# A change to a kernel

A Trainium2 kernel in Tile. Each change is traced through the code before it is run; then its result is given, and at the end why.

## The inputs

From the reference program:

~~~python
D_MODEL = 2048
BATCH = 1
SEQ = 256
DEPTH = 1
CHUNK = 64
N_MEM = 256
RET_WIDTH = D_MODEL // 2
RET_HEADS = 8
RET_HEAD_DIM = RET_WIDTH // RET_HEADS
LRU_WIDTH = D_MODEL - RET_WIDTH
LRU_BLOCKS = 8
LRU_BLOCK_DIM = LRU_WIDTH // LRU_BLOCKS
CONV_WIDTH = 4
LRU_C = 8.0
IN_COLS = 4 * RET_WIDTH + 2 * LRU_WIDTH
XATTN_HEADS = 4
XATTN_HEAD_DIM = D_MODEL // XATTN_HEADS
PEER_HEADS = 8
PEER_N_KEYS = 128
PEER_N_EXPERTS = PEER_N_KEYS * PEER_N_KEYS
PEER_QUERY_DIM = 256
PEER_HALF = PEER_QUERY_DIM // 2
PEER_TOPK = 16
PEER_BLOCK = 128
ROPE_BASE = 10000.0
NORM_EPS = 1e-6
GN_EPS = 1e-5
kernel_name = 'hybrid_retention_rglru_peer_layer'
_drawn_inputs = setup_inputs
def setup_inputs(seed: int = 0) -> dict:
    key = jax.random.key(seed)
    ks = jax.random.split(key, 32)
    f32 = jnp.float32
    L = DEPTH
    def nrm(k, shape, scale):
        return scale * jax.random.normal(k, shape, f32)
    def gain(k, shape):
        return 1.0 + 0.02 * jax.random.normal(k, shape, f32)
    lru_a = jax.random.uniform(ks[10], (L, LRU_WIDTH), f32, 0.9, 0.999)
    return {
        'x': jax.random.normal(ks[0], (BATCH, SEQ, D_MODEL), f32),
        'mem': jax.random.normal(ks[1], (BATCH, N_MEM, D_MODEL), f32),
        'mix_norm_g': gain(ks[2], (L, D_MODEL)),
        'w_in': nrm(ks[3], (L, D_MODEL, IN_COLS), D_MODEL ** -0.5),
        'ret_gn_g': gain(ks[4], (L, RET_WIDTH)),
        'conv_w': nrm(ks[5], (L, CONV_WIDTH, LRU_WIDTH), CONV_WIDTH ** -0.5),
        'conv_b': nrm(ks[6], (L, LRU_WIDTH), 0.01),
        'w_rg': nrm(ks[7], (L, LRU_BLOCKS, LRU_BLOCK_DIM, LRU_BLOCK_DIM), LRU_BLOCK_DIM ** -0.5),
        'b_rg': nrm(ks[8], (L, LRU_BLOCKS, LRU_BLOCK_DIM), 0.01),
        'w_ig': nrm(ks[9], (L, LRU_BLOCKS, LRU_BLOCK_DIM, LRU_BLOCK_DIM), LRU_BLOCK_DIM ** -0.5),
        'b_ig': nrm(ks[11], (L, LRU_BLOCKS, LRU_BLOCK_DIM), 0.01),
        'lru_lambda': jnp.log(lru_a) - jnp.log1p(-lru_a),
        'lru_norm_g': gain(ks[12], (L, LRU_WIDTH)),
        'w_out': nrm(ks[13], (L, D_MODEL, D_MODEL), D_MODEL ** -0.5),
        'xattn_norm_g': gain(ks[14], (L, D_MODEL)),
        'mem_norm_g': gain(ks[15], (L, D_MODEL)),
        'w_xq': nrm(ks[16], (L, D_MODEL, D_MODEL), D_MODEL ** -0.5),
        'w_xk': nrm(ks[17], (L, D_MODEL, D_MODEL), D_MODEL ** -0.5),
        'w_xv': nrm(ks[18], (L, D_MODEL, D_MODEL), D_MODEL ** -0.5),
        'w_xo': nrm(ks[19], (L, D_MODEL, D_MODEL), D_MODEL ** -0.5),
        'ffn_norm_g': gain(ks[20], (L, D_MODEL)),
        'peer_w_q': nrm(ks[21], (L, D_MODEL, PEER_HEADS * PEER_QUERY_DIM), D_MODEL ** -0.5),
        'peer_sub_keys': nrm(ks[22], (L, PEER_HEADS, 2, PEER_N_KEYS, PEER_HALF), PEER_HALF ** -0.5),
        'peer_u': nrm(ks[23], (L, PEER_N_EXPERTS, D_MODEL), D_MODEL ** -0.5),
        'peer_v': nrm(ks[24], (L, PEER_N_EXPERTS, D_MODEL), 0.25),
        'final_norm_g': gain(ks[25], (D_MODEL,)),
    }
def setup_inputs(seed=0):
    import zlib
    import numpy as np
    out = dict(_drawn_inputs(seed))
    spreads = {}
    factors = {'ret_gn_g': 5.348,
     'b_rg': 8.0,
     'b_ig': 8.0,
     'lru_norm_g': 3.709,
     'xattn_norm_g': 8.0,
     'mem_norm_g': 8.0,
     'ffn_norm_g': 30.352,
     'final_norm_g': 7.402}
    for name, (base, spread) in spreads.items():
        noise = np.random.default_rng([zlib.crc32(name.encode()), seed]).standard_normal(out[name].shape)
        drawn = base * np.exp(spread * noise) if base else spread * noise
        out[name] = __import__('jax').numpy.asarray(drawn.astype(out[name].dtype))
    for name, factor in factors.items():
        out[name] = (out[name] * factor).astype(out[name].dtype)
    return out
~~~

## The kernel

This version passes the check below. Parts that the changes do not touch are left out, as marked.

~~~python
from contextlib import ExitStack
import numpy as np
import concourse.bass as bass
import concourse.tile as tile
from concourse import mybir
from concourse._compat import with_exitstack
F32 = mybir.dt.float32
F32R = mybir.dt.float32r
I32 = mybir.dt.int32
U32 = mybir.dt.uint32
AF = mybir.ActivationFunctionType
ALU = mybir.AluOpType
AX = mybir.AxisListType
P = 128
D = 2048
KB = D // P
T = 256
TT = T // P
HD = 8
XH = 4
NQ = 4
QC = 32
EPS = 1e-6
GN_EPS = 1e-5
S_MIX, S_MEM, S_XAT, S_FFN = 0, 16, 32, 48
S_GN, S_CONV, S_CB, S_BR, S_BI, S_LAM, S_LG = 64, 72, 104, 112, 120, 128, 136
S_COLS = 144
RA, RB, RC = 1.1, 2.35, 1.125
RL = 1.4
RD = 96
RS = P - RD
NS = RS * P
NCH = RD // 8
BASE = 35
NSEL = 48
OVK = NSEL - BASE
LEAD = 6
CUT = 2
EARLY = 3
ROW, LOW, TOP = 0x1FFF, 0xFFFFF, 0x3FF00000
AHEAD = 3
ENGINES = None
class Weave:
    def __init__(self):
        self.sides = []
        self.credit = 0.0
        self.rate = 1.0
    def add(self, gen):
        self.sides.append(gen)
    def pump(self, n=1.0):
        self.credit = min(self.credit + n, 3.0)
        while self.credit > 0 and self.sides:
            try:
                self.credit -= next(self.sides[0]) or 0.5
            except StopIteration:
                self.sides.pop(0)
    def drain(self):
        while self.sides:
            self.credit = 1.0
            self.pump(1)
        self.credit = 0.0
@with_exitstack
def hybrid_layer_kernel(ctx: ExitStack, tc: tile.TileContext, a: dict, out: bass.AP, dbg=None):
    nc = tc.nc
    V, A, G, PE = nc.vector, nc.scalar, nc.gpsimd, nc.tensor
    cp = ctx.enter_context(tc.tile_pool(name="cp", bufs=1))
    ws = ctx.enter_context(tc.tile_pool(name="ws", bufs=1))
    b8 = ctx.enter_context(tc.tile_pool(name="b8", bufs=2))
    rp = ctx.enter_context(tc.tile_pool(name="rp", bufs=1))
    ps = ctx.enter_context(tc.tile_pool(name="ps", bufs=2, space=bass.MemoryType.PSUM))
    dp = ctx.enter_context(tc.tile_pool(name="dp", bufs=1, space=bass.MemoryType.DRAM))
    psx = tc.tile_pool(name="psx", bufs=2, space=bass.MemoryType.PSUM)
    banks = [ps, ps, psx.__enter__(), psx]
    banks[3] = banks[2]
    ps2 = tc.tile_pool(name="ps2", bufs=4, space=bass.MemoryType.PSUM)
# ... lines 76 to 78 left out
    def big(name):
        return b32.tile([P, KB, 2 * T], F32R, tag="big", name=name)
    def bigx(name):
        return b8.tile([P, KB, 2 * T], F32R, tag="X", name=name, bufs=1)
    def slot(tag, shape, name, dt=F32):
        return b8.tile(shape, dt, tag=tag, name=name, bufs=3 if tag == "ms" else 2)
    def mm(name):
        banks.append(banks.pop(0))
        return banks[-1].tile([P, 512], F32, tag="mm", name=name)
    def sm(name):
        return ps2_.tile([P, 512], F32, tag="sm", name=name)
    ident = cp.tile([P, P], F32, name="ident")
    iota = cp.tile([P, P], F32, name="iota")
    ones = cp.tile([P, P], F32, name="ones")
    def raw_tile(src):
        t = ws.tile([P, 1024], F32, tag="raw", name="raw", bufs=4)
        nc.sync.dma_start(t, src)
        return t
    def split(raw, hi=None, lo=None):
        if hi is None:
            hi = ws.tile([P, 1024], F32R, tag="hi", name="hi", bufs=4)
            lo = ws.tile([P, 1024], F32R, tag="lo", name="lo", bufs=3)
        A.copy(hi, raw)
        V.tensor_tensor(lo, raw, hi.bitcast(F32), op=ALU.subtract)
        return hi, lo
    def w_mms(j, hi, lo, xt, pt):
        highs = [(0, 8 * j + k) for k in range(8)]
        lows = [(1, 8 * j + k) for k in range(8)]
        for part, kb in highs + lows if j == 0 else highs[:7] + lows + highs[7:]:
            ks = slice((kb - 8 * j) * P, (kb - 8 * j + 1) * P)
            if part == 0:
                PE.matmul(pt, hi[:, ks], xt[:, kb, :], start=(kb == 0), stop=(kb == KB - 1))
            else:
                PE.matmul(pt[:, :T], lo[:, ks], xt[:, kb, :T], start=False, stop=False)
    def whalf(j, src, xt, pt, raw=None):
        hi, lo = split(raw_tile(src) if raw is None else raw)
        w_mms(j, hi, lo, xt, pt)
        wv.pump(wv.rate)
    def wblock(srcs, xt, pt):
        for j, src in enumerate(srcs):
            whalf(j, src, xt, pt)
    def wpair(w, xt, dsts, mid):
        pts = [mm("wp0"), mm("wp1")]
        for i in range(2):
            whalf(0, w[i, 0], xt, pts[i])
        mid()
        for i in range(2):
            whalf(1, w[i, 1], xt, pts[i])
            fold(pts[i], dsts[i])
    def fold(pt, dst):
        t = tp.tile([P, T], F32, tag="t1", name="fold", bufs=5)
        A.copy(t, pt[:, T:])
        V.tensor_tensor(dst, pt[:, :T], t, op=ALU.add)
# ... lines 132 to 153 left out
    def rsqrt(dst, ss, n, scale, eps):
        tag = dict(tag="t1", bufs=5) if n == T else dict(tag=f"rq{n}", bufs=2)
        ms = tp.tile([P, n], F32, name="rq_m", **tag)
        V.tensor_scalar(ms, ss, scale, eps, op0=ALU.mult, op1=ALU.add)
        s = tp.tile([P, n], F32, name="rq_s", **tag)
        A.activation(s, ms, AF.Sqrt)
        V.reciprocal(dst, s)
        V.tensor_tensor(s, dst, dst, op=ALU.mult)
        V.tensor_tensor(s, s, ms, op=ALU.mult)
        V.tensor_scalar(s, s, -0.5, 1.5, op0=ALU.mult, op1=ALU.add)
        V.tensor_tensor(dst, dst, s, op=ALU.mult)
    def rms_rows(src, r, name):
        ss4 = cp.tile([P, TT, 2], F32, name=f"{name}_ss4")
        for tt in range(TT):
            for hf in range(2):
                t = raw_tile(src[tt, :, hf * 1024:(hf + 1) * 1024])
                A.activation(t, t, AF.Square, accum_out=ss4[:, tt, hf:hf + 1])
                yield 1.5
        ss = cp.tile([P, TT], F32, name=f"{name}_ss")
        V.tensor_tensor(ss, ss4[:, :, 0], ss4[:, :, 1], op=ALU.add)
        rsqrt(r, ss, TT, 1.0 / D, EPS)
        yield 2.0
    def bcast_row(r, dst):
        dg = tp.tile([P, TT, P], F32, tag="t1", name="diag", bufs=5)
        for tt in range(TT):
            V.tensor_scalar(dg[:, tt], ident, r[:, tt:tt + 1], None, op0=ALU.mult)
        yield 1.0
        pt = sm("bc")
        PE.matmul(pt[:, :T], ones, dg.rearrange("p a b -> p (a b)"), start=True, stop=True)
        V.tensor_copy(dst, pt[:, :T])
        yield 0.3
    def split_x(dst, kb0, src4):
        A.copy(dst[:, kb0:kb0 + 4, :T], src4)
        V.tensor_tensor(dst[:, kb0:kb0 + 4, T:], src4, dst[:, kb0:kb0 + 4, :T].bitcast(F32),
                        op=ALU.subtract)
    def split_gx(dst, kb0, src4, c0):
        for k in range(src4.shape[1]):
            kb = kb0 + k
            g = small[:, c0 + kb:c0 + kb + 1]
            A.activation(dst[:, kb, :T], src4[:, k], AF.Copy, scale=g)
            V.scalar_tensor_tensor(dst[:, kb, T:], src4[:, k], g, dst[:, kb, :T].bitcast(F32),
                                   op0=ALU.mult, op1=ALU.subtract)
    pw = tc.tile_pool(name="pw", bufs=2)
    b32 = pw.__enter__()
    pa = tc.tile_pool(name="pa", bufs=1)
    tp = pa.__enter__()
    small = tp.tile([P, S_COLS], F32, name="small")
# ... lines 201 to 203 left out
    def stage_x(q):
        t = (yb, gT)[q // 2][:, 4 * (q % 2):4 * (q % 2) + 4, :]
        nc.sync.dma_start(t, a["xT"][q].rearrange("p (k t) -> p k t", t=T))
        return t
    def col_block(w, i, xt, dst):
        pt = mm("wb")
        wblock([w[i, 0], w[i, 1]], xt, pt)
        fold(pt, dst)
# ... lines 212 to 214 left out
    rx = cp.tile([P, TT], F32, name="rx")
    rxb = tp.tile([P, T], F32, tag="rowb", name="rxb")
    def prep_x():
        yield from rms_rows(a["x"], rx, "rx")
        yield from bcast_row(rx, rxb)
    p01 = [mm("w0"), mm("w1")]
    warm0 = tp.tile([P, 16], F32, name="warm0")
# ... lines 222 to 226 left out
    def first_high(n):
        h4.append(ws.tile([P, 1024], F32R, tag="hi", name="hi", bufs=4))
        A.copy(h4[n], r4[n])
    def first_low(n):
        l4.append(ws.tile([P, 1024], F32R, tag="lo", name="lo", bufs=3))
        V.tensor_tensor(l4[n], r4[n], h4[n].bitcast(F32), op=ALU.subtract)
    def first_mms(part, kb):
        j, k = divmod(kb, 8)
        ks = slice(k * P, (k + 1) * P)
        for i in range(2):
            if part == 0:
                PE.matmul(p01[i], h4[2 * j + i][:, ks], xT[:, kb, :], start=(kb == 0), stop=(kb == KB - 1))
            else:
                PE.matmul(p01[i][:, :T], l4[2 * j + i][:, ks], xT[:, kb, :T], start=False, stop=False)
# ... lines 241 to 265 left out
    def lru():
        wv.rate = RL
        lam = tp.tile([P, 8], F32, name="lam")
        m = tp.tile([P, 8], F32, name="lam_m")
        e = tp.tile([P, 8], F32, name="lam_e")
        w = tp.tile([P, 8], F32, name="lam_w")
        x = tp.tile([P, 8], F32, tag="t1", name="lam_x", bufs=5)
        nc.sync.dma_start(x, a["small"][:, S_LAM:S_LAM + 8])
        V.tensor_scalar(m, x, -1.0, None, op0=ALU.mult)
        V.tensor_tensor(e, m, x, op=ALU.min)
        A.activation(e, e, AF.Exp)
        V.tensor_scalar(w, e, 1.0, None, op0=ALU.add)
        yield 0.8
        l = tp.tile([P, 8], F32, name="lam_l")
        z = tp.tile([P, 8], F32, name="lam_z")
        A.activation(l, w, AF.Ln)
        V.tensor_scalar(w, w, -1.0, None, op0=ALU.add)
        V.tensor_scalar(z, w, 0.0, None, op0=ALU.is_equal)
        V.tensor_tensor(w, w, z, op=ALU.add)
        V.reciprocal(w, w)
        V.tensor_tensor(w, w, l, op=ALU.mult)
        V.tensor_tensor(w, w, z, op=ALU.add)
        V.tensor_tensor(w, w, e, op=ALU.mult)
        V.tensor_scalar(m, x, 0.0, None, op0=ALU.min)
        V.tensor_tensor(lam, m, w, op=ALU.subtract)
        V.tensor_scalar(lam, lam, -4.0, None, op0=ALU.mult)
        yield 1.5
        lt = b32.tile([P, 4, 8, T], F32, tag="big", name="lt")
# ... lines 294 to 297 left out
        for g in range(9):
            if g < 8:
# ... lines 300 to 306 left out
                wr[g] = tp.tile([P, 2, P], F32, tag="t1", name="wri", bufs=5)
# ... lines 308 to 350 left out
        pt = sm("lss")
# ... lines 352 to 364 left out
    def lru_fin(g):
        split_x(cat["t"], 8 + g, lru_out[0][:, g:g + 4])
        wv.credit -= 1.2
    rm = cp.tile([P, TT], F32, name="rm")
    mem = {}
    def prep_mem():
        yield from rms_rows(a["mem"], rm, "rm")
        rmb = tp.tile([P, T], F32, tag="t1", name="rmb", bufs=5)
# ... lines 373 to 398 left out
    def retention():
        cs = tp.tile([P, TT, 2, 64], F32, tag="t1", name="cs", bufs=5)
        nc.sync.dma_start(cs, a["cs"])
        for t in (qt, kt):
            for tt in range(TT):
# ... lines 404 to 406 left out
                m1 = tp.tile([P, 8, 64], F32, tag="t2", name="ro1", bufs=4)
                m2 = tp.tile([P, 8, 64], F32, tag="t2", name="ro2", bufs=4)
                m3 = tp.tile([P, 8, 64], F32, tag="t2", name="ro3", bufs=4)
# ... lines 410 to 419 left out
        st = tp.tile([P, TT, HD, 6], F32, name="gn_st")
        mv = tp.tile([P, TT, HD, 2], F32, name="gn_mv")
        for h in range(HD):
            hs = slice(h * P, (h + 1) * P)
            md = tp.tile([P, 384], F32, tag="md", name="md")
# ... lines 425 to 429 left out
            qk = tp.tile([P, 2, T], F32, tag="t2", name="qk", bufs=4)
# ... lines 431 to 435 left out
            sT = tp.tile([P, 384], F32, tag="t2", name="sT", bufs=4)
# ... lines 437 to 448 left out
        vr = tp.tile([P, TT * HD], F32, name="gn_v")
        V.tensor_copy(vr, mv.rearrange("p a h c -> p (a h) c")[:, :, 1])
        rs = tp.tile([P, TT * HD], F32, name="gn_r")
# ... lines 452 to 487 left out
    pt = mm("wb")
# ... lines 489 to 491 left out
    kv = b32.tile([P, 2, KB, T], F32, tag="big", name="kv")
# ... lines 493 to 502 left out
    for tt in range(TT):
        nc.sync.dma_start(h[tt], a["x"][tt])
    def h_chunk(p2, n, ss, dst, g0):
        ns = slice(n * 512, (n + 1) * 512)
        for tt in range(TT):
# ... lines 508 to 523 left out
        for tt in range(TT):
            j = tp.tile([P, 512], F32, tag="t2", name="sqj", bufs=4)
            A.activation(j, h[tt][:, ns], AF.Square, accum_out=ss[:, tt, n:n + 1])
        yield 0.2
    def h_rms(ss, r, name):
        s2 = cp.tile([P, TT], F32, name=f"{name}_s2")
        V.tensor_reduce(s2, ss, axis=AX.X, op=ALU.add)
        rsqrt(r, s2, TT, 1.0 / D, EPS)
        yield 1.5
    ss1 = cp.tile([P, TT, 4], F32, name="ss1")
# ... lines 534 to 539 left out
    rsc = cp.tile([P, TT], F32, name="rsc")
    def prep_r1():
        r1 = cp.tile([P, TT], F32, name="r1")
        yield from h_rms(ss1, r1, "r1")
        V.tensor_scalar(rsc, r1, 512.0 ** -0.5, None, op0=ALU.mult)
    qx = [slot("ms", [P, 8, T], f"qx{i}") for i in range(2)]
    oT = big("oT")
    def attend(hd):
        pt = sm("xs")
        pm = tp.tile([P, TT, T], F32, tag="t2", name="xp", bufs=4)
        mx = tp.tile([P, TT], F32, tag="xm", name="xm", bufs=2)
        sm_ = tp.tile([P, TT], F32, tag="xsum", name="xsum", bufs=2)
        for tt in range(TT):
# ... lines 553 to 558 left out
        V.tensor_tensor(mx, mx, rsc, op=ALU.mult)
        V.tensor_scalar(mx, mx, -1.0, None, op0=ALU.mult)
        for tt in range(TT):
# ... lines 562 to 565 left out
        for tt in range(TT):
# ... lines 567 to 572 left out
        pT = tp.tile([P, TT, T], F32, tag="t2", name="xpT", bufs=4)
# ... lines 574 to 587 left out
    def mid_q():
        wv.drain()
        wv.add(prep_r1())
# ... lines 591 to 595 left out
    ss2 = cp.tile([P, TT, 4], F32, name="ss2")
# ... lines 597 to 600 left out
    r2 = cp.tile([P, TT], F32, name="r2")
    r2b = tp.tile([P, T], F32, tag="rowb", name="r2b")
    hd = dp.tile([TT, P, D], F32, name="hd")
    hn = dp.tile([T, D], F32, name="hn")
    qp = [slot("qs", [P, 8, T], f"qp{i}") for i in range(2)]
    xn = bigx("xn")
    kq = b32.tile([P, 8192], F32, tag="big", name="kq")
# ... lines 608 to 613 left out
    def normed():
        yield from h_rms(ss2, r2, "r2")
        for tt in range(TT):
# ... lines 617 to 619 left out
        for kb in range(0, KB + 2, 2):
            nxt = None
            if kb < KB:
                t = tp.tile([P, 2, T], F32, tag="t2", name="nrm", bufs=4)
# ... lines 624 to 635 left out
        for tt in range(TT):
# ... lines 637 to 639 left out
    def sub_scores(b):
        pt = sm("sub")
        for tt in range(TT):
            PE.matmul(pt[:, tt * P:(tt + 1) * P], qp[b // 8][:, b % 8, tt * P:(tt + 1) * P],
                      keys[:, b, :], start=True, stop=True)
        for tt in range(TT):
            A.activation(sub[tt][:, b, :], pt[:, tt * P:(tt + 1) * P], AF.Copy, scale=r2[:, tt:tt + 1])
        subs.add(b)
    def top16(src, vals, ids):
        for r in range(2):
            rs = slice(r * 8, r * 8 + 8)
            V.max(vals[:, rs], src)
            V.max_index(ids[:, rs], vals[:, rs], src)
            if r == 0:
                V.match_replace(src, vals[:, rs], src, -3.0e38)
    i1T, rT, gtT, key, work, sel, sel2, idx = ({} for _ in range(8))
    flag = cp.tile([P, TT], F32, name="flag")
    def route():
# ... lines 658 to 668 left out
        for tt in range(TT):
            for hh in range(8):
# ... lines 671 to 675 left out
                cand = rp.tile([P, 16, 16], F32, tag="cand", name="cand")
# ... lines 677 to 688 left out
            for c in range(2):
                for h0 in range(0, 8, 2):
                    hs = slice(h0, h0 + 2)
                    eq = rp.tile([P, 2, 16, 16], F32, tag="eq", name="eq")
# ... lines 693 to 704 left out
            rr = tp.tile([P, P], F32, tag="rr", name="rr")
            tmp = tp.tile([P, P], F32, tag="gj", name="gj")
# ... lines 707 to 713 left out
            trio = pgt.tile([P, 3, P], F32, tag=f"trio{tt}", name="trio")
            A.copy(trio, pt[:, :3 * P].rearrange("p (a b) -> p a b", a=3))
            i1T[tt], rT[tt], gtT[tt] = trio[:, 0], trio[:, 1], trio[:, 2]
            key[tt] = tp.tile([P, P], F32, tag=f"key{tt}", name="key")
            work[tt] = tp.tile([P, P], F32, tag=f"work{tt}", name="work")
            if tt == 0:
                jb = pgt.tile([P, P], F32, tag="jb", name="jb")
# ... lines 721 to 739 left out
    def pick(tt, b):
        for src, dst in ((key[tt], sel[tt]), (work[tt], sel2[tt])):
            V.max(dst[:, 8 * b:8 * b + 8], src)
            V.match_replace(src, dst[:, 8 * b:8 * b + 8], src, -1.0e9)
    def rows_of(tt, s):
        n = s.stop - s.start
        t = tp.tile([P, NSEL], F32, tag="gj", name="gj")[:, :n].bitcast(U32)
        a, b, ix = sel[tt][:, s].bitcast(U32), sel2[tt][:, s].bitcast(U32), idx[tt][:, s].bitcast(U32)
        V.tensor_scalar(t, a, 31, 14, op0=ALU.logical_shift_right, op1=ALU.logical_shift_left)
        V.tensor_scalar(ix, a, ROW, None, op0=ALU.bitwise_and)
        V.tensor_tensor(ix, ix, t, op=ALU.bitwise_or)
        V.tensor_scalar(t, a, 7, TOP, op0=ALU.logical_shift_left, op1=ALU.bitwise_and)
        V.tensor_scalar(b, b, LOW, None, op0=ALU.bitwise_and)
        V.tensor_tensor(b, b, t, op=ALU.bitwise_or)
        V.scalar_tensor_tensor(sel2[tt][:, s], sel[tt][:, s], 0.0, sel2[tt][:, s], op0=ALU.is_ge, op1=ALU.mult)
    fit = cp.tile([P, TT], F32, name="fit")
    spl, ov = {}, {}
    def compact():
        ct = pgt.tile([P, 5, TT], F32, tag="ct", name="ct")
        cnt, more, off, end, tok = (ct[:, n] for n in range(5))
        tri = rp.tile([P, P + 1], F32, tag="cand", name="tri")
        nc.sync.dma_start(tri, a["tri"])
        for tt in range(TT):
            sel[tt] = tp.tile([P, NSEL], F32, tag=f"sel{tt}", name="sel")
            sel2[tt] = tp.tile([P, NSEL], F32, tag=f"gts{tt}", name="sel2")
            idx[tt] = tp.tile([P, NSEL], I32, tag=f"idx{tt}", name="idx")
# ... lines 766 to 768 left out
            m8 = pgt.tile([P, OVK], F32, tag="m8", name="m8")
# ... lines 770 to 775 left out
            ov[tt] = pgt.tile([P, OVK], F32, tag=f"ov{tt}", name="ov")
            V.tensor_copy(ov[tt], idx[tt][:, BASE:])
            yield 1.4
        pt = sm("off")
# ... lines 780 to 782 left out
        V.tensor_tensor(end, off, cnt, op=ALU.add)
        V.tensor_scalar(fit, end, float(P), None, op0=ALU.is_le)
        V.tensor_tensor(cnt, fit, more, op=ALU.mult)
        V.tensor_tensor(fit, fit, cnt, op=ALU.subtract)
        V.tensor_scalar(flag, fit, -1.0, 1.0, op0=ALU.mult, op1=ALU.add)
        own = rp.tile([P, TT, P], F32, tag="eq", name="own")
        yield 0.8
        for tt in range(TT):
            cut = tp.tile([P, P], F32, tag="gj", name="cut")
# ... lines 792 to 796 left out
        spl["t"] = tp.tile([P, TT], F32, tag="spt", name="spt")
        spl["ti"] = tp.tile([P, TT], I32, tag="spti", name="spti")
        spl["i"] = tp.tile([P, TT], I32, tag="spi", name="spi")
        spl["g"] = tp.tile([P, 8], F32, tag="spg", name="spg")[:, :TT]
        for b in range(TT):
# ... lines 802 to 808 left out
            ls = pgt.tile([P, 2 * OVK + 2], F32, tag="ls", name="ls")
# ... lines 810 to 814 left out
            w1 = pgt.tile([P, 2], F32, tag="w1", name="w1")
            V.tensor_scalar(w1[:, 0:1], ls[:, 2 * OVK + 1:], -1.0, None, op0=ALU.mult)
            V.tensor_tensor(w1[:, 0:1], w1[:, 0:1], tri[:, P:], op=ALU.add)
            j1 = tp.tile([P, NSEL], F32, tag="gj", name="j1")
# ... lines 819 to 828 left out
    def turns(one, two):
        for x in one:
            yield x
            y = next(two, None)
            if y is not None:
                yield y
        yield from two
    ring = []
    acts = {}
    gd = dp.tile([NCH - 1, P, T // 16, 8, 16], F32, name="gd")
    def gbuild():
        prev = None
        gs = None
        for n in range(T // 4 + 1):
            nxt = None
            tt, t0 = divmod(4 * n, P)
            ss = slice(t0, t0 + 4)
            if n < T // 4:
                o1 = pgt.tile([P, 4, P], F32, tag="o1", name="o1", bufs=2)
                V.tensor_tensor(o1, iota[:, None, :].to_broadcast([P, 4, P]),
                                i1T[tt][:, ss, None].to_broadcast([P, 4, P]), op=ALU.is_equal)
                o2 = pgt.tile([P, 4, P], F32, tag="o2", name="o2", bufs=2)
                V.tensor_tensor(o2[:, :, :RD], iota[:, None, :RD].to_broadcast([P, 4, RD]),
                                rT[tt][:, ss, None].to_broadcast([P, 4, RD]), op=ALU.is_equal)
                for j in range(4):
                    A.activation(o2[:, j, :RD], o2[:, j, :RD], AF.Copy, scale=gtT[tt][:, t0 + j:t0 + j + 1])
                nxt = (o1, o2)
                yield 0.9
            if prev:
                o1, o2 = prev
                m = n - 1
                if m % 4 == 0:
                    gs = slot("qs", [P, NCH, 8, 16], "gs")
                pt = sm("G")
                for j in range(4):
                    PE.matmul(pt[:, :4 * RD].rearrange("p (c t) -> p c t", t=4)[:, :, j], o1[:, j, :],
                              o2[:, j, :RD], start=True, stop=True)
                g0 = 4 * (m % 4)
                (V.tensor_copy if m % 2 else A.copy)(
                    gs[:, :, :, g0:g0 + 4], pt[:, :4 * RD].rearrange("p (c x t) -> p c x t", t=4, x=8))
                if m % 4 == 3:
                    G.dma_start(gd[:, :, m // 4].rearrange("q p c t -> p q c t"), gs[:, 1:])
                    while "u0" not in done:
                        yield 3.0
                    av = acts[0][:, :, 4 * m - 12:4 * m + 4]
                    V.tensor_tensor(av, gs[:, 0], av, op=ALU.mult)
                yield 0.4
            prev = nxt
        done.add("gbuild")
    ahs, spare = {}, {}
    def u_chunk(i, blocks):
        act = acts[i] = tp.tile([P, 8, T], F32, tag="act", name=f"act{i}", bufs=LEAD)
        for c in blocks:
            pt = mm("U") if i or c else pt0
            if i or c:
                wblock([a["U"][8 * i + c, j] for j in range(2)], xn, pt)
            t = tp.tile([P, T], F32, tag="fold", name="foldu", bufs=2)
            A.copy(t, pt[:, T:])
            V.tensor_tensor(t, pt[:, :T], t, op=ALU.add)
            A.activation(act[:, c, :], t, AF.Gelu_apprx_tanh)
    def v_mms(ah, al, hi, lo, q, pts, first=True, last=True):
        for part in range(2):
            for tt, pt in pts:
                t_ = slice(tt * P, (tt + 1) * P)
                for k in range(2):
                    c = 2 * q + k
                    w = slice(k * 512, (k + 1) * 512)
                    if part == 0:
                        PE.matmul(pt, ah[:, c, t_], hi[:, w], start=(first and c == 0), stop=False)
                        PE.matmul(pt, al[:, c, t_], hi[:, w], start=False, stop=False)
                    else:
                        PE.matmul(pt, ah[:, c, t_], lo[:, w], start=False, stop=(last and c == 7))
    def v_unit(ah, al, i, dc):
        kept = dc < 3
        pts = acc[dc] if kept else (mm("V0"), mm("V1"))
        first, last = not kept or i == 0, not kept or i == NCH - 1
        late = i == NCH - 1
        for q in range(4):
            hi, lo = split(raw_tile(a["V"][i, dc, q]))
# ... lines 908 to 913 left out
        if last:
            ds = slice(dc * 512, (dc + 1) * 512)
            for tt in range(TT):
                V.tensor_tensor(hh[tt][:, ds], hh[tt][:, ds], pts[tt], op=ALU.add)
    def v_steps(i):
        for dc in (0, 3, 1, 2):
            kept = dc < 3
            box = []
            def products(hi, lo, q, dc=dc, kept=kept, box=box):
                if not box:
                    box.extend(acc[dc] if kept else (mm("V0"), mm("V1")))
                ah, al = ahs[i]
                v_mms(ah, al, hi, lo, q, list(enumerate(box)), not kept or i == 0, not kept)
            def added(dc=dc, kept=kept, box=box):
                if not kept:
                    ds = slice(dc * 512, (dc + 1) * 512)
                    for tt in range(TT):
                        V.tensor_tensor(hh[tt][:, ds], hh[tt][:, ds], box[tt], op=ALU.add)
            for q in range(4):
                yield (a["V"][i, dc, q], lambda hi, lo, q=q, f=products: f(hi, lo, q),
                       {1: [(None, added)]} if q == 3 else {})
    def u_steps(i):
        box = {}
        def products(hi, lo, c, j):
            if j == 0:
                box[c] = mm("U")
            w_mms(j, hi, lo, xn, box[c])
        def halved(c):
            box["t", c] = t = tp.tile([P, T], F32, tag="fold", name="foldu", bufs=2)
            A.copy(t, box[c][:, T:])
        def summed(c):
            t = box["t", c]
            V.tensor_tensor(t, box[c][:, :T], t, op=ALU.add)
        def curved(c):
            if i not in acts:
                acts[i] = tp.tile([P, 8, T], F32, tag="act", name=f"act{i}", bufs=LEAD)
            A.activation(acts[i][:, c, :], box["t", c], AF.Gelu_apprx_tanh)
        for c in range(8):
            for j in range(2):
                post = {}
                if j == 1:
                    post = {1: [(lambda c=c: halved(c), lambda c=c: summed(c))],
                            2: [(lambda c=c: curved(c), None)]}
                yield a["U"][8 * i + c, j], lambda hi, lo, c=c, j=j: products(hi, lo, c, j), post
    def prep_steps(i):
        box = []
        def gate(g, tt):
            av = acts[i][:, :, tt * P:(tt + 1) * P].rearrange("p c (b t) -> p c b t", t=16)
            V.tensor_tensor(av, g.rearrange("p (b c t) -> p c b t", c=8, t=16), av, op=ALU.mult)
        def rounded(k):
            if k == 0:
                if NCH - LEAD < i < NCH - 1:
                    if "x" not in spare:
                        spare["x"] = bigx("xe").rearrange("p a b -> p (a b)").rearrange(
                            "p (n c e t) -> p n c e t", n=2, c=2, e=8)
                    box.extend((spare["x"][:, i % 2, 0], spare["x"][:, i % 2, 1]))
                else:
                    box.append(tp.tile([P, 8, T], F32R, tag="ah", name="ah"))
                    box.append(tp.tile([P, 8, T], F32R, tag="al", name="al"))
                ahs[i] = box
            s = slice(4 * k, 4 * k + 4)
            A.copy(box[0][:, s], acts[i][:, s])
        def left(k):
            s = slice(4 * k, 4 * k + 4)
            V.tensor_tensor(box[1][:, s], acts[i][:, s], box[0][:, s].bitcast(F32), op=ALU.subtract)
        post = {2: [(lambda: rounded(0), None)], 4: [(lambda: rounded(1), lambda: left(0))],
                6: [(None, lambda: left(1))]}
        if i == 0:
            return [(None, None, post)]
        return [(gd[i - 1, :, 8 * tt:8 * tt + 8].rearrange("p b c t -> p (b c t)"),
                 lambda g, tt=tt: gate(g, tt), post if tt else {}) for tt in range(TT)]
    def woven(main, extra, first, apart):
        main, extra = list(main), list(extra)
        for n, e in enumerate(extra):
            main.insert(first + n * apart, ("G",) + e)
        return [m if m[0] == "G" else ("W",) + m for m in main]
    def run(steps):
        raws, his, los, later, taken = {}, {}, {}, {}, set()
        spot = [ws.tile([P, 1024], F32, tag="raw", name="raw", bufs=4) for _ in range(4)]
        spot += [pct.tile([P, 1024], F32, name=f"raw{n}") for n in (4, 5)]
        staged = {}
        for tag, ts in (("al", (4, 5)), ("ah", (7, 8))):
            pair = tp.tile([P, 2, 1024], F32, tag=tag, name="early")
            staged.update({t: pair[:, n] for n, t in enumerate(ts)})
        def load(t):
            if 0 <= t < len(steps) and t not in raws and t not in taken:
                taken.add(t)
                raws[t] = staged.get(t, spot[t % 6])
                nc.sync.dma_start(raws[t], steps[t][1])
        def high(t):
            if 0 <= t < len(steps) and steps[t][0] == "W":
                his[t] = ws.tile([P, 1024], F32R, tag="hi", name="hi", bufs=4)
                A.copy(his[t], raws[t])
        def low(t):
            if 0 <= t < len(steps):
                if steps[t][0] == "W":
                    los[t] = ws.tile([P, 1024], F32R, tag="lo", name="lo", bufs=3)
                    V.tensor_tensor(los[t], raws[t], his[t].bitcast(F32), op=ALU.subtract)
                else:
                    steps[t][2](raws[t])
                del raws[t]
        for t in (0, 1, 2, 3, 4, 5, 7, 8):
            load(t)
        for t in range(3):
            high(t)
        for t in range(2):
            low(t)
            load(t + 6)
        for t, step in enumerate(steps):
            if t == 8:
                for tt in range(TT):
                    nc.sync.dma_start(hh[tt], hd[tt])
            now = later.pop(t, [])
            for f, _ in now:
                if f:
                    f()
            high(t + 3)
            low(t + 2)
            load(t + 8)
            if step[0] == "W":
                step[2](his.pop(t), los.pop(t))
            for _, f in now:
                if f:
                    f()
            for n, fs in step[3].items():
                later.setdefault(t + n, []).extend(fs)
            if step[0] == "W":
                wv.pump(wv.rate)
        for t in sorted(later):
            for f in [x[0] for x in later[t]] + [x[1] for x in later[t]]:
                if f:
                    f()
    def rows(tab, tt, k):
        gat = ring[turn[0] % len(ring)]
        turn[0] += 1
        G.indirect_dma_start(gat, None, a[tab], bass.IndirectOffsetOnAxis(ap=idx[tt][:, k:k + 1], axis=0),
                             bounds_check=NS - 1, oob_is_err=False)
        return gat
    turn = [0]
    dots, coef = {}, {}
    def dot(tt, k0, n, k, gat):
        if k == 0:
            dots[tt, k0] = tp.tile([P, 8], F32, tag="dots", name="dots", bufs=3)
        V.scalar_tensor_tensor(gat, gat, 1.0, h[0], op0=ALU.mult, op1=ALU.mult,
                               accum_out=dots[tt, k0][:, k:k + 1])
        if k == n - 1:
            c = coef[tt, k0] = tp.tile([P, 8], F32, tag="coef", name="coef", bufs=3)
            A.activation(c[:, :n], dots[tt, k0][:, :n], AF.Gelu_apprx_tanh)
            V.tensor_tensor(c[:, :n], c[:, :n], sel2[tt][:, k0:k0 + n], op=ALU.mult)
    def axpy(tt, k0, n, k, gat):
        V.scalar_tensor_tensor(hh[tt], gat, coef[tt, k0][:, k:k + 1], hh[tt], op0=ALU.mult, op1=ALU.add)
    kept_h = [0]
    def hold(tt):
        if kept_h[0] != tt:
            kept_h[0] = tt
            G.dma_start(h[0], hn[tt * P:(tt + 1) * P, :])
# ... lines 1070 to 1107 left out
    def blocks_of(tt, k0, k1):
        return [(tt, k, min(8, k1 - k)) for k in range(k0, k1, 8)]
    def fetch(dst, src, n, ix):
        G.indirect_dma_start(dst, None, src, bass.IndirectOffsetOnAxis(ap=ix, axis=0),
                             bounds_check=n - 1, oob_is_err=False)
        return dst
    def next_gat():
        turn[0] += 1
        return ring[(turn[0] - 1) % len(ring)]
    def spill_x(b, dst):
        if b == 0:
            kept_h[0] = None
        return fetch(dst, hn, T, spl["ti"][:, b:b + 1])
    def spill_dot(b, u, x):
        if b == 0:
            spl["d"] = cp.tile([P, TT], F32, name="od")
        V.scalar_tensor_tensor(u, u, 1.0, x, op0=ALU.mult, op1=ALU.mult, accum_out=spl["d"][:, b:b + 1])
    def spill_weights():
        od = spl["d"]
        A.activation(od, od, AF.Gelu_apprx_tanh)
        V.tensor_tensor(od, od, spl["g"], op=ALU.mult)
        spl["oh"] = rp.tile([P, TT, P], F32, tag="eq", name="oh")
        for b in range(TT):
            bs = slice(b, b + 1)
            V.tensor_scalar(spl["oh"][:, b], iota, spl["t"][:, bs], od[:, bs], op0=ALU.is_equal, op1=ALU.mult)
    def spill_rows():
        for b in range(TT):
            fetch(spl["v"][b], a["Vs"], NS, spl["i"][:, b:b + 1])
    def rest():
        pt = mm("fl")
        PE.matmul(pt[:, :TT], ones, flag, start=True, stop=True)
        more = cp.tile([P, 1], F32, name="more")
        V.tensor_reduce(more, pt[:, :TT], axis=AX.X, op=ALU.add)
        many = cp.tile([P, 1], I32, name="many")
        V.tensor_copy(many, more)
        left = nc.values_load(many[:1, :1], min_val=0, max_val=T)
        with tc.If(left > 0):
            for tt in range(TT):
                V.tensor_scalar(fit[:, tt:tt + 1], fit[:, tt:tt + 1], 32768.0, None, op0=ALU.mult)
                far = tp.tile([P, NSEL], F32, tag="gj", name="far")[:, BASE:]
# ... lines 1148 to 1159 left out
    def v_final(i):
        ss3 = cp.tile([P, TT, 4], F32, name="ss3")
        fg = tp.tile([P, D], F32, tag="act", name="fg", bufs=LEAD)
        nc.sync.dma_start(fg, a["fg"].to_broadcast([P, D]))
        fin = tp.tile([P, 4, 512], F32, tag="act", name="fin", bufs=LEAD)
        sq = fin[:, :2]
        warm = cp.tile([P, 1], F32, name="warm")
        A.activation(warm, spl["oh"][:, 0, 0:1], AF.Sqrt, scale=0.0)
        def square(tt, dc):
            ds = slice(dc * 512, (dc + 1) * 512)
            j = sq[:, dc % 2]
            A.activation(j, hh[tt][:, ds], AF.Square, accum_out=ss3[:, tt, dc:dc + 1])
        ah, al = ahs.pop(i)
        for dc in range(3):
            v_unit(ah, al, i, dc)
            ds = slice(dc * 512, (dc + 1) * 512)
            for tt in range(TT):
                square(tt, dc)
                G.tensor_tensor(hh[tt][:, ds], hh[tt][:, ds], fg[:, ds], op=ALU.mult)
        vl = bigx("vl").rearrange("p a b -> p (a b)").rearrange("p (q c n) -> p q c n", q=4, c=2)
        for q in range(4):
            split(raw_tile(a["V"][i, 3, q]), vl[:, q, 0], vl[:, q, 1])
        ds = slice(3 * 512, 4 * 512)
        s3 = cp.tile([P, TT], F32, name="s3")
        rf = cp.tile([P, TT], F32, name="rf")
        for tt in range(TT):
            pt = mm("V0")
            for q in range(4):
                v_mms(ah, al, vl[:, q, 0], vl[:, q, 1], q, [(tt, pt)], last=False)
            PE.matmul(pt, spl["oh"][:, tt], spl["v"][tt][:, ds], start=False, stop=True)
            V.tensor_tensor(hh[tt][:, ds], hh[tt][:, ds], pt, op=ALU.add)
            square(tt, 3)
# ... lines 1192 to 1196 left out
            o = out[0, tt * P:(tt + 1) * P]
            A.activation(ho, ho, AF.Copy, scale=rr)
            A.dma_start(o[:, 1536:], ho)
            for c0 in (0, 512, 1024):
                cs_ = slice(c0, c0 + 512)
                V.tensor_scalar(hh[tt][:, cs_], hh[tt][:, cs_], rr, None, op0=ALU.mult)
                nc.sync.dma_start(o[:, cs_], hh[tt][:, cs_])
    def mid_p():
        wv.drain()
        wv.add(normed())
        wv.add(route())
# ... lines 1208 to 1219 left out
    pb = tc.tile_pool(name="pb", bufs=1, reuse_waits="tile")
    tp = pb.__enter__()
    pg = tc.tile_pool(name="pg", bufs=1)
    pgt = pg.__enter__()
    done.add("pb")
    wv.add(turns(gbuild(), compact()))
    wv.rate = RB
    for i in range(LEAD):
        u_chunk(i, range(8 if i < LEAD - 1 else CUT))
        done.add(f"u{i}")
    wv.drain()
# ... lines 1231 to 1235 left out
    pc = tc.tile_pool(name="pc", bufs=1, reuse_waits="tile")
    pct = pc.__enter__()
    pj = tc.tile_pool(name="pj", bufs=1, space=bass.MemoryType.PSUM)
    pjt = pj.__enter__()
    acc = [[pjt.tile([P, 512], F32, name=f"acc{dc}{tt}") for tt in range(TT)] for dc in range(3)]
    wv.rate = RC
    wv.add(chosen(blocks_of(0, 0, BASE) + blocks_of(1, 0, BASE), True))
    stream = [u for i in range(LEAD - 1, NCH) for u in u_steps(i)][2 * CUT:]
    first = 2 * (8 - CUT) + 2 * EARLY
    steps = woven(stream[:first], [], 0, 0)
    for n, fs in prep_steps(0)[0][2].items():
        steps[8][3].setdefault(n, []).extend(fs)
    del stream[:first]
    for i in range(NCH - 1):
        if stream:
            steps += woven(v_steps(i), [], 0, 0)
            steps += woven(stream[:16], prep_steps(i + 1), 1, 4)
            del stream[:16]
        else:
            steps += woven(v_steps(i), prep_steps(i + 1), 2, 4)
    with tc.manual_schedule(engines=ENGINES):
        run(steps)
    wv.drain()
    rest()
    v_final(NCH - 1)
    pj.__exit__(None, None, None)
    pc.__exit__(None, None, None)
    pb.__exit__(None, None, None)
def _wstat(w):
    n = w.shape[1] // P
    return np.ascontiguousarray(w.reshape(2, 8, P, n, P).transpose(3, 0, 2, 1, 4)).reshape(n, 2, P, 1024)
def _xstat(w):
    n = w.shape[1] // 512
    return np.ascontiguousarray(w.reshape(8, 2, P, n, 512).transpose(3, 0, 2, 1, 4)).reshape(n, 8, P, 1024)
def _cols(v):
    return np.asarray(v).reshape(-1, P).T
def _actT(x):
    return np.ascontiguousarray(x.T.reshape(4, 4, P, T).transpose(0, 2, 1, 3)).reshape(4, P, 1024)
def _constants():
    pos = np.arange(T, dtype=np.float32)
# ... lines 1276 to 1286 left out
    iota = np.tile(np.arange(P, dtype=np.float32), (P, 1))
# ... lines 1288 to 1291 left out
def arrange(i):
# ... lines 1293 to 1299 left out
    d["small"] = np.concatenate(
        [_cols(i["mix_norm_g"][0]), _cols(i["mem_norm_g"][0]), _cols(i["xattn_norm_g"][0]),
         _cols(i["ffn_norm_g"][0]), _cols(i["ret_gn_g"][0]),
         i["conv_w"][0].reshape(4, 8, P).transpose(2, 1, 0).reshape(P, 32), _cols(i["conv_b"][0]),
         i["b_rg"][0].T, i["b_ig"][0].T, _cols(i["lru_lambda"][0]), _cols(i["lru_norm_g"][0])], axis=1)
    d["wri"] = np.stack([i["w_rg"][0], i["w_ig"][0]], axis=2)
# ... lines 1306 to 1312 left out
    d["w_pq"] = _wstat(i["peer_w_q"][0])
    d["keysT"] = i["peer_sub_keys"][0].reshape(16, P, P).transpose(2, 0, 1)
    lane = np.arange(P)
    where = lane[None, :] * P + (lane[:, None] - lane[None, :]) % P
    u, v = i["peer_u"][0], i["peer_v"][0]
    d["U"] = u[where[:RD]].reshape(RD, P, 2, 8, P).transpose(0, 2, 4, 3, 1).reshape(RD, 2, P, 1024)
    d["V"] = v[where[:RD]].reshape(NCH, 4, 2, P, 4, 512).transpose(0, 4, 1, 3, 2, 5).reshape(NCH, 4, 4, P, 1024)
    d["Us"] = u[where[RD:].reshape(-1)]
    d["Vs"] = v[where[RD:].reshape(-1)]
    d["fng"] = i["ffn_norm_g"].reshape(1, D)
    d["fg"] = i["final_norm_g"].reshape(1, D)
    return {k: np.ascontiguousarray(v) for k, v in d.items()}
def kernel(**inputs):
    import concourse.bacc as bacc
    from concourse.bass_utils import run_bass_kernel_spmd
    arrays = {f"in_{k}_dram": v for k, v in arrange(inputs).items()}
    nc = bacc.Bacc("TRN2", target_bir_lowering=False, num_devices=1, dynamic_dma_scratch_size=4096)
    aps = {}
    for k, v in arrays.items():
        aps[k[3:-5]] = nc.dram_tensor(k, v.shape, mybir.dt.from_np(v.dtype), kind="ExternalInput").ap()
    out = nc.dram_tensor("out_0_dram", (1, T, D), F32, kind="ExternalOutput").ap()
    with tile.TileContext(nc) as tc:
        hybrid_layer_kernel(tc, aps, out)
    r = run_bass_kernel_spmd(nc, [arrays], core_ids=[0])
    return r.results[0]["out_0_dram"]
~~~

## The check

Each version is built for the chip and then run in the instruction-level simulator with its race detector on. The run must end, and the outputs must be finite and agree with the reference within bounds. A version can fail by a data race, a semaphore race, a deadlock, NaN or inf, wrong values, a read of memory that it has not written, or a refusal by the build. The simulator fills memory that was never written with NaN and refuses most reads of bytes that still belong to an earlier tile. Tile gives a tile its slot at its first write; tiles of one tag take their slots in the order in which the code first writes them, while other ready work may be reordered; a deadlock over slots is found when the kernel is built.

## Change 1, to the kernel above

~~~diff
--- before.py
+++ after.py
@@ -25,13 +25,14 @@
 S_MIX, S_MEM, S_XAT, S_FFN = 0, 16, 32, 48
 S_GN, S_CONV, S_CB, S_BR, S_BI, S_LAM, S_LG = 64, 72, 104, 112, 120, 128, 136
 S_COLS = 144
-RA, RB, RC = 1.1, 2.35, 1.125
+RA, RB, RC = 1.1, 2.35, 1.24
 RL = 1.4
-RD = 96
+RD = 94
 RS = P - RD
 NS = RS * P
-NCH = RD // 8
-BASE = 35
+NCH = (RD + 7) // 8
+RG = 8 * NCH
+BASE = 38
 NSEL = 48
 OVK = NSEL - BASE
 LEAD = 6
@@ -848,10 +849,10 @@
                 V.tensor_tensor(o1, iota[:, None, :].to_broadcast([P, 4, P]),
                                 i1T[tt][:, ss, None].to_broadcast([P, 4, P]), op=ALU.is_equal)
                 o2 = pgt.tile([P, 4, P], F32, tag="o2", name="o2", bufs=2)
-                V.tensor_tensor(o2[:, :, :RD], iota[:, None, :RD].to_broadcast([P, 4, RD]),
-                                rT[tt][:, ss, None].to_broadcast([P, 4, RD]), op=ALU.is_equal)
+                V.tensor_tensor(o2[:, :, :RG], iota[:, None, :RG].to_broadcast([P, 4, RG]),
+                                rT[tt][:, ss, None].to_broadcast([P, 4, RG]), op=ALU.is_equal)
                 for j in range(4):
-                    A.activation(o2[:, j, :RD], o2[:, j, :RD], AF.Copy, scale=gtT[tt][:, t0 + j:t0 + j + 1])
+                    A.activation(o2[:, j, :RG], o2[:, j, :RG], AF.Copy, scale=gtT[tt][:, t0 + j:t0 + j + 1])
                 nxt = (o1, o2)
                 yield 0.9
             if prev:
@@ -861,11 +862,11 @@
                     gs = slot("qs", [P, NCH, 8, 16], "gs")
                 pt = sm("G")
                 for j in range(4):
-                    PE.matmul(pt[:, :4 * RD].rearrange("p (c t) -> p c t", t=4)[:, :, j], o1[:, j, :],
-                              o2[:, j, :RD], start=True, stop=True)
+                    PE.matmul(pt[:, :4 * RG].rearrange("p (c t) -> p c t", t=4)[:, :, j], o1[:, j, :],
+                              o2[:, j, :RG], start=True, stop=True)
                 g0 = 4 * (m % 4)
                 (V.tensor_copy if m % 2 else A.copy)(
-                    gs[:, :, :, g0:g0 + 4], pt[:, :4 * RD].rearrange("p (c x t) -> p c x t", t=4, x=8))
+                    gs[:, :, :, g0:g0 + 4], pt[:, :4 * RG].rearrange("p (c x t) -> p c x t", t=4, x=8))
                 if m % 4 == 3:
                     G.dma_start(gd[:, :, m // 4].rearrange("q p c t -> p q c t"), gs[:, 1:])
                     while "u0" not in done:
@@ -876,6 +877,8 @@
             prev = nxt
         done.add("gbuild")
     ahs, spare = {}, {}
+    def width(i):
+        return min(8, RD - 8 * i)
     def u_chunk(i, blocks):
         act = acts[i] = tp.tile([P, 8, T], F32, tag="act", name=f"act{i}", bufs=LEAD)
         for c in blocks:
@@ -903,7 +906,7 @@
         pts = acc[dc] if kept else (mm("V0"), mm("V1"))
         first, last = not kept or i == 0, not kept or i == NCH - 1
         late = i == NCH - 1
-        for q in range(4):
+        for q in range(width(i) // 2):
             hi, lo = split(raw_tile(a["V"][i, dc, q]))
             v_mms(ah, al, hi, lo, q, list(enumerate(pts)), first, last and not late)
             wv.pump(wv.rate)
@@ -948,7 +951,7 @@
             if i not in acts:
                 acts[i] = tp.tile([P, 8, T], F32, tag="act", name=f"act{i}", bufs=LEAD)
             A.activation(acts[i][:, c, :], box["t", c], AF.Gelu_apprx_tanh)
-        for c in range(8):
+        for c in range(width(i)):
             for j in range(2):
                 post = {}
                 if j == 1:
@@ -958,8 +961,9 @@
     def prep_steps(i):
         box = []
         def gate(g, tt):
-            av = acts[i][:, :, tt * P:(tt + 1) * P].rearrange("p c (b t) -> p c b t", t=16)
-            V.tensor_tensor(av, g.rearrange("p (b c t) -> p c b t", c=8, t=16), av, op=ALU.mult)
+            n = width(i)
+            av = acts[i][:, :n, tt * P:(tt + 1) * P].rearrange("p c (b t) -> p c b t", t=16)
+            V.tensor_tensor(av, g.rearrange("p (b c t) -> p c b t", c=8, t=16)[:, :n], av, op=ALU.mult)
         def rounded(k):
             if k == 0:
                 if NCH - LEAD < i < NCH - 1:
@@ -971,13 +975,15 @@
                     box.append(tp.tile([P, 8, T], F32R, tag="ah", name="ah"))
                     box.append(tp.tile([P, 8, T], F32R, tag="al", name="al"))
                 ahs[i] = box
-            s = slice(4 * k, 4 * k + 4)
+            s = slice(4 * k, min(4 * k + 4, width(i)))
             A.copy(box[0][:, s], acts[i][:, s])
         def left(k):
-            s = slice(4 * k, 4 * k + 4)
+            s = slice(4 * k, min(4 * k + 4, width(i)))
             V.tensor_tensor(box[1][:, s], acts[i][:, s], box[0][:, s].bitcast(F32), op=ALU.subtract)
-        post = {2: [(lambda: rounded(0), None)], 4: [(lambda: rounded(1), lambda: left(0))],
-                6: [(None, lambda: left(1))]}
+        post = {2: [(lambda: rounded(0), None)], 4: [(None, lambda: left(0))]}
+        if width(i) > 4:
+            post = {2: [(lambda: rounded(0), None)], 4: [(lambda: rounded(1), lambda: left(0))],
+                    6: [(None, lambda: left(1))]}
         if i == 0:
             return [(None, None, post)]
         return [(gd[i - 1, :, 8 * tt:8 * tt + 8].rearrange("p b c t -> p (b c t)"),
@@ -1177,14 +1183,14 @@
                 square(tt, dc)
                 G.tensor_tensor(hh[tt][:, ds], hh[tt][:, ds], fg[:, ds], op=ALU.mult)
         vl = bigx("vl").rearrange("p a b -> p (a b)").rearrange("p (q c n) -> p q c n", q=4, c=2)
-        for q in range(4):
+        for q in range(width(i) // 2):
             split(raw_tile(a["V"][i, 3, q]), vl[:, q, 0], vl[:, q, 1])
         ds = slice(3 * 512, 4 * 512)
         s3 = cp.tile([P, TT], F32, name="s3")
         rf = cp.tile([P, TT], F32, name="rf")
         for tt in range(TT):
             pt = mm("V0")
-            for q in range(4):
+            for q in range(width(i) // 2):
                 v_mms(ah, al, vl[:, q, 0], vl[:, q, 1], q, [(tt, pt)], last=False)
             PE.matmul(pt, spl["oh"][:, tt], spl["v"][tt][:, ds], start=False, stop=True)
             V.tensor_tensor(hh[tt][:, ds], hh[tt][:, ds], pt, op=ALU.add)
@@ -1316,7 +1322,7 @@
     where = lane[None, :] * P + (lane[:, None] - lane[None, :]) % P
     u, v = i["peer_u"][0], i["peer_v"][0]
     d["U"] = u[where[:RD]].reshape(RD, P, 2, 8, P).transpose(0, 2, 4, 3, 1).reshape(RD, 2, P, 1024)
-    d["V"] = v[where[:RD]].reshape(NCH, 4, 2, P, 4, 512).transpose(0, 4, 1, 3, 2, 5).reshape(NCH, 4, 4, P, 1024)
+    d["V"] = v[where[:RG]].reshape(NCH, 4, 2, P, 4, 512).transpose(0, 4, 1, 3, 2, 5).reshape(NCH, 4, 4, P, 1024)
     d["Us"] = u[where[RD:].reshape(-1)]
     d["Vs"] = v[where[RD:].reshape(-1)]
     d["fng"] = i["ffn_norm_g"].reshape(1, D)
~~~

### Trace

1. Hunks in order.
- Constants: `RC` 1.125→1.24; `RD` 96→94, so `RS`=34, `NS`=4352, `NCH`=(94+7)//8=12 (unchanged), new `RG`=96; `BASE` 35→38, so `OVK` 13→10.
- `gbuild`, one-hot part: `RD`→`RG` on `o2`, `iota`, `rT`.
- `gbuild`, matmul and copy: `RD`→`RG` on PSUM tile "G" (tag `sm`) and `gs` (tag `qs`).
- New `width(i)`.
- `v_unit`: `q` range; touches `a["V"]`, tags `raw`/`hi`/`lo`, `acc`.
- `u_steps`: `c` range; touches `a["U"]`, tags `mm`, `fold`, `act`, and the length of `stream`.
- `gate`, `rounded`, `left`, `post`: slices of `acts[i]`, `ah`/`al`/`spare["x"]`.
- `v_final`: both `q` ranges; `vl` (tag `X`), PSUM "V0".
- `arrange`: `d["V"]` takes `RG` rows.

2. Values and shapes. `width(i)`=8 for i=0..10; `width(11)`=min(8, 94−88)=6. `d["V"]`: 96 rows of `where` × 128 × 2048 = 12·4·2·128·4·512, so the reshape fits and the array is as before. `d["U"]` has 94 blocks; the last read is `a["U"][8*11+5, j]` = block 93. `u_chunk` runs only i=0..5. `Us`/`Vs` have 34·128=4352 rows, `bounds_check=NS - 1`=4351, below `ROW`=8191. All in range.

3. `gbuild`. `RG`=96 equals the old `RD`, so every instruction keeps its shape: 4·96=384 fp32 columns in one bank, `gs` [P,12,8,16]. Columns r=94,95 now hold gates of experts that also belong to the sparse tables. Are they counted twice? They land in `gd[10]` at c=6,7; `gate` reads `[:, :n]` with n=6 and drops them, and step 6 shows no V product for c=6,7. Counted once, provided the sparse path picks them up (step 8).

4. Stream. Chunks 5..10 give 16 steps each, chunk 11 gives 12: 96+12=108, less `2 * CUT`=4 → 104 (was 108). `first`=12+6=18 → 86 left. These 18 are chunk 5 c2..7 and chunk 6 c0..2.
- i=0: stream = chunk 6 c3..7, chunk 7 c0..2, prep(1).
- i=4: chunk 10 c3..7, chunk 11 c0..2, prep(5); 86−80=6 left.
- i=5: chunk 11 c3..5, 6 steps (was 10), prep(6).
- i=6..10: `else` branch, 16 V steps with prep(i+1) at positions 2 and 6.

For i=5, `woven` inserts at 1 (length 7), then at 5 (length 8). Positions from the segment start s: 0 W, 1 G, 2–4 W, 5 G, 6–7 W; `v_steps(6)` starts at s+8.

5. Is `ahs[6]` fully written before `v_steps(6)` reads it? The post of step s+5 gives `rounded(0)` at s+7, `rounded(1)` and `left(0)` at s+9, `left(1)` at s+11. In `run`, `for f, _ in now` precedes `step[2](...)`, and `for _, f in now` follows it.
- s+8 (dc=0, q=0): `ah, al = ahs[6]` exists since s+7. `v_mms` issues `PE.matmul(pt, ah[:, c, t_], ...)` for c=0,1: written at s+7. Then `PE.matmul(pt, al[:, c, t_], hi[:, w], start=False, stop=False)` for c=0,1. `box[1][:, 0:4]` is written only by `left(0)`, traced at s+9 after that step's products.
- s+9 (q=1): `al[:, 2:4]` read, again before `left(0)`.
- s+10 (q=2): `ah[:, 4:6]` written at s+9; `al[:, 4:6]` waits for `left(1)` at s+11, after the products.
- s+11 (q=3): `al[:, 6:8]` read before `left(1)`.

In the passing code the segment had 12 steps: `left(1)` at s+11, first V step at s+12, an exact fit. The four removed steps take that margin away. The reads now precede the writes in program order, so Tile orders each `left` after the reads, not before.

What do those bytes hold? `NCH - LEAD < i < NCH - 1` is 6 < i < 11, false for i=6, so chunk 6 gets fresh tiles of tags `ah` and `al` in pool `pb` with `bufs=1`. The tile `al` of chunk 6 has no write at s+8; its single slot still carries chunk 5's residual, last read by `v_steps(5)`, which ended at s−1. The TensorE read at s+8 is a read of a tile never written, over bytes of an earlier tile. This follows from trace order and so holds on every schedule. The printed lines do not show how the builder treats a tile read before its first write.

6. Last chunk. prep(11) sits in the i=10 segment: G at 2 and 6 of 18, `left(1)` at 12, inside `run`. `acts[11][:, 0:6]` is written by `curved` by s+9 of step 4's last segment (post 2 of s+7), long before. `rounded(1)`, `left(1)` use slice(4, 6). `v_unit` and `v_final` run q=0..2, c≤5, matching the writes to `ah`, `al` and `vl[:, q]`. `stop=(last and c == 7)`: in `v_unit` i=11 passes `last and not late`=False, in `v_final` `last=False` with the spill matmul carrying `stop=True`; no group loses its end. `start=(first and c == 0)` is untouched. `v_steps` covers only i≤10, all width 8. The rest of `v_unit` (lines 908–913) is left out apart from the diff context.

7. Other uses of the shorter segment.
- Gates: `low(t + 2)` runs a G step two steps early: s−1 and s+3. `acts[6]` was finished in the i=0 segment. Closed.
- Tag `act`, `bufs=LEAD`=6: `acts[11]` is first written in the i=4 segment at chunk 11 c0, whose position did not move.
- Tag `ah`: `rounded(0)` at s+7 follows the last read of chunk 5 at s−1.
- `spot[t % 6]`: `load(t + 8)` follows `low(t + 2)`, the same slot, independent of the step count.
- prep(7) to prep(10) write `spare["x"]` (tag `X`, shared with `xn`): `rounded(0)` at s+8+6+2=s+16, after the last U step at s+7 that reads `xn`.
- `if width(i) > 4` holds for all i, so `post` is the old dictionary.

8. `BASE`, `OVK`, `RC`. `blocks_of(tt, 0, 38)` gives sizes 8,8,8,8,6, within `dots`/`coef` [P,8] and `NSEL`=48. `m8`, `ov` [P,10] and `ls` [P,22] shrink. `RC` only paces `wv.pump`; `wv.drain()` finishes the remainder. The left-out lines of `route`, `compact`, `chosen`, `rest` and `_constants` are not judged.

9. Weighing. One certain fault: with chunk 11 shortened, the i=5 segment is 8 steps long, and the matmuls of `v_steps(6)`, dc=0, read chunk 6's `al` before `left(0)` and `left(1)` write it. No race arises, since Tile orders the later write after the reads. Wrong values would be slight, `al` being a rounding residual, and they come only after the read itself. A build refusal for a tile without a slot is possible but not shown by printed lines. The forecast is that the simulator refuses the read at step s+8 as unwritten or stale tile data.

Verdict before the run: it reads memory that it has not written, or goes out of bounds (chance of passing: 4 in 100).

### Result

The version read memory that it had not written, or went out of bounds.

~~~text
RuntimeError: Attempt to read data for sbuf tensor al_15711 (id: 2128) accessed memory that's potentially conflicting with
  - al_14972 (line 976, id: 2051)
~~~

## Trying a fix

Step 5 found it: al_15711 (id 2128) is chunk 6's `al`, read before any write; al_14972 (id 2051, allocated on line 976) is chunk 5's, still in the slot. Ten `U` steps must again precede `v_steps(6)`; segment i=0 can give up four.

~~~diff
--- before.py
+++ after.py
@@ -1256,6 +1256,7 @@
         if stream:
             steps += woven(v_steps(i), [], 0, 0)
-            steps += woven(stream[:16], prep_steps(i + 1), 1, 4)
-            del stream[:16]
+            share = 16 if i else 2 * width(NCH - 1)
+            steps += woven(stream[:share], prep_steps(i + 1), 1, 4)
+            del stream[:share]
         else:
             steps += woven(v_steps(i), prep_steps(i + 1), 2, 4)
~~~

The 86 steps now split as 12, four times 16, then 10. Segment 5 again has 12 steps, so `left(1)` at s+11 precedes `v_steps(6)` at s+12. Segment 0 has 14, also enough. Chunks 7 to 11 start later relative to the preparation that frees their `act` slots, so that tag stays ordered. The remaining risk is a fault in left-out lines using `BASE`, `OVK` or `width`, especially in the final chunk. Chance of passing: 85 in 100.

The patched version passed the check.

The run confirms the cause and the patch in the simulator; the patched version was not run on a chip. The patch cures the fault and keeps the change, moving the last four `U` steps of each of segments 0 to 4 behind the `v_steps` call that follows it.

"Ten `U` steps must": eight would also suffice by position, untested. "Chunks 7 to 11 start later": 8 to 11; chunk 7 still starts at the same step of segment 0.

With `width(NCH - 1)` of 2, segment 0 would be too short.

## Why change 1 failed

The deciding rule comes from the code: each `left` call must be traced before the V steps that read its columns. Before the change, the segment's length alone ensured that; nothing in `woven` or `run` checks it.

A chip would likely be harmed too: the order is fixed in the code, so `acc[0]` would take stale residuals; the size of the error is not run.

The trace in hindsight. Step 5 decided it, using the stream count of step 4. Two parts of step 5 are false. `woven(v_steps(i), prep_steps(i + 1), 2, 4)` puts a gate step at s+10, so q=2 stands at s+11 and q=3 at s+12. There q=3 reads `al[:, 6:8]` after `left(1)`; q=0 to q=2 of dc=0 read their columns too early, which leaves the verdict as it was.

Nor was the passing segment "an exact fit": with the first V step at s+10, `left(0)` at s+9 and `left(1)` at s+11 would still precede their first readers, at s+10 and s+13.

The result settles the doubt of steps 5 and 9: the build accepted this read before the tile's first write, and the simulator refused it. Step 3 (sparse path taking r=94,95), step 6 (rest of `v_unit`) and step 8 (`route`, `compact`, `chosen`, `rest`) rested on left-out lines; the patched version keeps `RD = 94` and `BASE = 38`, which clears them in the simulator for these inputs. Step 9's "Wrong values would be slight" is a guess, not run.

To carry over. When a change shortens a step list on which work is deferred by fixed offsets, recount for each shortened segment the step of each deferred write against the step of its first reader, including whether the write runs before or after that step's products.
